# A change to a kernel

A Trainium2 kernel in raw Bass. Each change is traced through the code before it is run; then its result is given, and at the end why.

## The inputs

From the reference program:

~~~python
D_MODEL = 1024
BATCH = 1
SEQ = 2048
DEPTH = 2
RET_HEADS = 4
RET_QK_DIM = 64
RET_V_DIM = 128
RET_CHUNK = 128
MLA_HEADS = 4
MLA_Q_RANK = 384
MLA_KV_RANK = 256
MLA_NOPE_DIM = 128
MLA_ROPE_DIM = 64
MLA_V_DIM = 128
ATTN_BLOCK = 128
ROPE_DIM = 64
ROPE_BASE = 10000.0
CONV_WIDTH = D_MODEL
CONV_KERNEL = 31
EPS = 1e-6
RET_WIDTH = RET_HEADS * RET_V_DIM
MLA_WIDTH = MLA_HEADS * MLA_V_DIM
MIX_WIDTH = RET_WIDTH + MLA_WIDTH
EV_SPLITS = (RET_HEADS * RET_QK_DIM, RET_HEADS * RET_QK_DIM, RET_WIDTH, RET_WIDTH,
             MLA_Q_RANK, MLA_KV_RANK, MLA_ROPE_DIM, MLA_WIDTH)
EV_IN_WIDTH = 2 * RET_HEADS * RET_QK_DIM + 2 * RET_WIDTH + MLA_Q_RANK + MLA_KV_RANK + MLA_ROPE_DIM + MLA_WIDTH
OD_IN_WIDTH = 3 * CONV_WIDTH
N_EVEN = (DEPTH + 1) // 2
N_ODD = DEPTH // 2
kernel_name = 'hybrid_retention_mla_conformer_encoder'
~~~

The reference program's inputs, by name, type and shape:

~~~text
x: float32 [1, 2048, 1024]
c: float32 [1, 1024]
positions: int32 [1, 2048]
ada_w: float32 [2, 1024, 3072]
ada_b: float32 [2, 3072]
pre_g: float32 [2, 1024]
post_g: float32 [2, 1024]
ev_w_in: float32 [1, 1024, 2752]
ev_dec_f: float32 [1, 4]
ev_dec_b: float32 [1, 4]
ev_q_norm_g: float32 [1, 384]
ev_w_uq: float32 [1, 384, 768]
ev_kv_norm_g: float32 [1, 256]
ev_w_ukv: float32 [1, 256, 1024]
ev_w_out: float32 [1, 1024, 1024]
od_w_in: float32 [1, 1024, 3072]
od_b_in: float32 [1, 3072]
od_dw_w: float32 [1, 31, 1024]
od_dw_b: float32 [1, 1024]
od_ln_g: float32 [1, 1024]
od_ln_b: float32 [1, 1024]
od_w_out: float32 [1, 1024, 1024]
~~~

## The kernel

This version passes the check below. Parts that the changes do not touch are left out, as marked.

~~~python
import math
from contextlib import ExitStack
import concourse.bass as bass
from concourse import mybir
F32 = mybir.dt.float32
F32R = mybir.dt.float32r
I32 = mybir.dt.int32
ALU = mybir.AluOpType
ACT = mybir.ActivationFunctionType
AX = mybir.AxisListType
P = 128
D = 1024
S = 2048
# ... lines 14 to 17 left out
DK, DV = 64, 128
# ... lines 19 to 26 left out
BANK = 512
# ... lines 28 to 56 left out
def hold(eng, st, sem, value):
    eng.wait_ge(sem, value)
    if not isinstance(value, int):
        eng.sem_inc(st.held, 1)
# ... lines 61 to 65 left out
    def sem(name):
        taken.append(nc.alloc_semaphore(name=name))
        return taken[-1]
# ... lines 69 to 71 left out
    st = Store()
    def sb(name, shape, dt=F32):
        return ctx.enter_context(nc.sbuf_tensor(name, shape, dt))
    def sb_early(name, shape, dt=F32):
        return early.enter_context(nc.sbuf_tensor(name, shape, dt))
    st.const = sb("const", [P, C_FWD])
    st.cols = sb("cols", [P, K_END])
    st.silu_c = sb("silu_c", [P, KD])
    st.gain = sb("gain", [P, 2, KD])
    st.shift = sb("shift", [P, 2, KD])
    st.gate = [sb("gate0", [P, D])]
    st.q_w = sb("q_w", [P, H, 2])
    st.k_w = sb("k_w", [P, H, 2])
    st.c_w = sb("c_w", [P, 2, H])
    st.held = ctx.enter_context(nc.semaphore("held"))
    st.neg_half = sb("neg_half", [P, 8])
    st.tail = sb("tail", [P, 8])
    st.lg = sb("lg", [P, 2 * H])
    st.early_at = nc.sbuf_base
    st.cos = sb_early("cos", [P, NT, HALF])
    st.sin = sb_early("sin", [P, NT, HALF])
    st.table = sb_early("table", [P, C_END - C_FWD])
    st.decay = sb_early("decay", [P, H, P])
# ... lines 95 to 97 left out
    st.h_t = dram("h_t", [NT, P, D])
    st.ret_pack = dram("ret_pack", [NT, P, RP_END])
    st.mix = dram("mix", [S, D])
    st.q_t = dram("q_t", [H, P, S])
    st.k_t = dram("k_t", [H, P, S])
    st.qr_t = dram("qr_t", [H, ROPE, S])
    st.v = dram("v", [S, H * DV])
    st.mla_gate = dram("mla_gate", [S, H * DV])
    st.x1 = dram("x1", [S, D])
    st.conv = dram("conv", [KD, P, S])
    st.odd_gate = dram("odd_gate", [KD, P, S])
    return st
def setup(nc, st, const, cols, row, positions, turning, ada_w, layer, w, w_hi, w_lo, w_raw, w_in, xt, x_pieces, xn, ps_h, spare):
    with ExitStack() as ctx:
        def sb(name, shape, dt=F32):
            return ctx.enter_context(nc.sbuf_tensor(name, shape, dt))
        sem = counters(nc, ctx)
# ... lines 115 to 133 left out
        dec_ps = ctx.enter_context(nc.psum_tensor("dec_ps", [P, BANK], F32))
        mod_ps = ctx.enter_context(nc.psum_tensor("mod_ps", [P, BANK], F32))
        acc_ps = ctx.enter_context(nc.psum_tensor("acc_ps", [P, 2 * D], F32))
# ... lines 137 to 270 left out
        def _(dve):
# ... lines 272 to 332 left out
            step(dve.tensor_reduce(mods_pe[:], mod_ps[:, 0:2 * KD * NPE].rearrange("p (m k) -> p m k", k=NPE), AX.X, ALU.add))
            for m in range(4):
                dve.wait_ge(mod_turned, m + 1)
                ins = dve.tensor_reduce(mods[:, 4 * m:4 * m + 4], acc_ps[:, m * BANK:(m + 1) * BANK].rearrange("p (a b) -> p a b", b=P),
                                        AX.X, ALU.add)
# ... lines 338 to 345 left out
def project_retention(nc, st, x, xt, xn, ps_h, w_hi, w_lo, w_raw, w_in, h_hi, h_lo, pack, ahead, ada_w):
    with ExitStack() as ctx:
        def sb(name, shape, dt=F32):
            return ctx.enter_context(nc.sbuf_tensor(name, shape, dt))
        sem = counters(nc, ctx)
# ... lines 351 to 361 left out
        def bank(name):
            return ctx.enter_context(nc.psum_tensor(name, [P, BANK], F32))
        ps_h0, ps_h1 = ps_h
        ps_qk, ps_v, ps_g, ps_qf, ps_t, ps_kv = [
            bank(n) for n in ("ps_qk", "ps_v", "ps_g", "ps_qf", "ps_t", "ps_kv")]
# ... lines 367 to 687 left out
def project_mla(nc, st, w_in, w_uq, w_ukv, first_raw, h_hi, h_lo, h_lo_at, pack, places, kr_keep, early, k_in, q_in, begun):
    with ExitStack() as ctx:
        def sb(name, shape, dt=F32):
            return ctx.enter_context(nc.sbuf_tensor(name, shape, dt))
        sem = counters(nc, ctx)
# ... lines 693 to 726 left out
        def bank(name):
            return ctx.enter_context(nc.psum_tensor(name, [P, BANK], F32))
        ps_cq, ps_ckv, ps_mg, ps_s, ps_o, ps_tq, ps_tk, ps_tr = [
            bank(n) for n in ("ps_cq", "ps_ckv", "ps_mg", "ps_s", "ps_o", "ps_tq", "ps_tk", "ps_tr")]
# ... lines 731 to 746 left out
        s_done = sem("s_done")
# ... lines 748 to 972 left out
        def _(dve):
# ... lines 974 to 976 left out
            def tile(t, s, pair):
# ... lines 978 to 991 left out
                hold(dve, st, s_done, t + 1)
                for a, ps in enumerate((ps_s, ps_o)):
# ... lines 994 to 1005 left out
                for h in range(H):
                    ins = dve.bn_stats(stats[:, h, :], ps_o[:, h * DV:(h + 1) * DV])
# ... lines 1008 to 1019 left out
                for h in range(H):
                    ins = dve.tensor_scalar(mixr[s][:, h * DV:(h + 1) * DV], ps_o[:, h * DV:(h + 1) * DV],
# ... lines 1022 to 1030 left out
                z = ps_s[:, 0:H * ROPE].rearrange("p (h f) -> p h f", f=HALF)
# ... lines 1032 to 1075 left out
        def _(pe):
# ... lines 1077 to 1121 left out
            def tile(t, s, pair):
                pe.wait_ge(lo_ready, t + 1)
                first = t == 0
                if first:
# ... lines 1126 to 1135 left out
                for h in range(H):
                    r = slice((h % 2) * DK, (h % 2 + 1) * DK)
                    c = (h // 2) * P
                    mm = pe.matmul((ps_s, ps_o)[h % 2][:, c:c + P], pack[s][r, RP_K + c:RP_K + c + P],
                                   pack[s][r, RP_Q + c:RP_Q + c + P], start=True, stop=True)
                mm.then_inc(s_done, 1)
                pe.wait_ge(mg_out, t)
                if first:
# ... lines 1144 to 1152 left out
                for h in range(H):
                    pe.matmul(ps_o[:, h * DV:(h + 1) * DV], sd[:, h * P:(h + 1) * P],
                              pack[s][:, RP_V + h * DV:RP_V + (h + 1) * DV], start=True, stop=False)
                    mm = pe.matmul(ps_o[:, h * DV:(h + 1) * DV], pack[s][:, RP_QF + h * P:RP_QF + (h + 1) * P],
# ... lines 1157 to 1159 left out
                if first:
# ... lines 1161 to 1168 left out
                up(ps_s, uq_hi, uq_lo, NOPE + ROPE, NOPE, ROPE, QR // P, 0, qr_done)
# ... lines 1170 to 1186 left out
        src = kr_keep[a * ROPE:(a + 1) * ROPE, 2 * q * P:2 * (q + 1) * P].rearrange("p (n t) -> p n t", t=P)
        dve.wait_ge(begun.kr_hi, 4 * q + 2 * a + 2)
        high = kr_rows(tensor, rows, q, a).bitcast(F32)
        dve.tensor_tensor(kr_rows(begun.kr_same, 1, q, a), src, high, ALU.subtract).then_inc(begun.kr_ready, 1)
        dve.tensor_tensor(kr_rows(begun.kr_swap, 0, q, a), src, high, ALU.subtract).then_inc(begun.kr_ready, 1)
def k_high(act, begun, k_st, k_in, q):
    act.wait_ge(k_in[q], 16)
    act.activation(begun.k_hi[:, q * BANK:(q + 1) * BANK], k_st[:], ACT.Copy).then_inc(begun.khi_done, 1)
def k_low(pool, begun, k_st, q):
    c = slice(q * BANK, (q + 1) * BANK)
    pool.wait_ge(begun.khi_done, q + 1)
    pool.tensor_tensor(begun.k_lo[:, c], k_st[:], begun.k_hi[:, c].bitcast(F32), ALU.subtract).then_inc(begun.klo_done, 1)
def q_high(dve, begun, early, q_in):
    q_st, qr_st = early[0:2]
    dve.wait_ge(q_in, 48)
    dve.tensor_copy(begun.q_rot[0:ROPE, :], qr_st[0:ROPE, :])
    dve.tensor_copy(begun.q_high[ROPE:P, :], qr_st[ROPE:P, :]).then_inc(begun.rot_hi, 1)
    dve.tensor_copy(begun.q_hi[:], q_st[:]).then_inc(begun.qhi_done, 1)
def q_low(dve, begun, early):
    q_st, qr_st = early[0:2]
    dve.wait_ge(begun.rot_hi, 1)
    dve.tensor_tensor(begun.q_rot[ROPE:P, :], qr_st[ROPE:P, :], begun.q_high[ROPE:P, :].bitcast(F32),
                      ALU.subtract).then_inc(begun.rot_ready, 1)
    dve.wait_ge(begun.qhi_done, 1)
    dve.tensor_tensor(begun.q_lo[:], q_st[:], begun.q_hi[:].bitcast(F32), ALU.subtract).then_inc(begun.qlo_first, 1)
def first_scores(nc, ctx, base, early_at):
    KB = 1024
    f = Store()
    def at(name, offset, n):
        return nc.alloc_sbuf_tensor_at(name, [P, n], F32R, offset=offset)
    def sem(name):
        return ctx.enter_context(nc.semaphore(name))
    f.k_at, f.kr_at = base, early_at + 28 * KB
    f.k_hi, f.k_lo = at("k_hi0", base + 8 * KB, S), at("k_lo0", base + 16 * KB, S)
    f.kr_same, f.kr_swap = at("kr_same", f.kr_at, S), at("kr_swap", f.kr_at + 8 * KB, S)
    f.q_hi, f.q_lo, f.q_rot = [at(f"q_{n}0", f.kr_at + (16 + 4 * i) * KB, BANK) for i, n in enumerate(("hi", "lo", "rot"))]
    f.q_high = at("q_high0", f.kr_at + 26 * KB, BANK)
    f.khi_done, f.klo_done, f.kr_hi, f.kr_ready, f.rot_hi, f.rot_ready, f.qhi_done, f.qlo_first = [
        sem(n) for n in ("khi_done", "klo_done", "kr_hi", "kr_ready", "rot_hi", "rot_ready", "qhi_done", "qlo_first")]
    f.heads_stored = [sem(f"heads_stored{i}") for i in range(3)]
    f.rot_stored, f.k3_hi, f.k3_ready = [sem(n) for n in ("rot_stored", "k3_hi", "k3_ready")]
    f.rows_stored = sem("rows_stored")
    return f
def attention(nc, st, ada_w, acc, kr_keep, early_at, early, k_in, q_in, begun, w_out, w_raw, w_lo, mix, mix_in, xt, x, x_in, out_stored):
    with ExitStack() as ctx:
        def sb(name, shape, dt=F32):
            return ctx.enter_context(nc.sbuf_tensor(name, shape, dt))
        sem = counters(nc, ctx)
        QB = 4
        GQ = QB * P
        NG = H * S // GQ
        NK = S // P
        assert nc.sbuf_base == begun.k_at
        k1_hi = sb("k_hi1", [P, S], F32R)
        sb("first_place", [P, 2 * S])
        k_hi, k_lo = [begun.k_hi, k1_hi], [begun.k_lo, sb("k_lo1", [P, S], F32R)]
        sb("before_early", [P, (early_at - nc.sbuf_base) // 4])
        assert nc.sbuf_base == early_at
        sb("early_place", [P, 5 * BANK])
        q_st, qr_st, *k_st = early
        k_st.append(sb("k_st3", [P, BANK]))
        v_hi, v_lo = [sb(f"v_{x}", [P, NK, DV], F32R) for x in ("hi", "lo")]
        w_hi_at = (nc.sbuf_base + 31) // 32 * 32
        w_hi = nc.alloc_sbuf_tensor_at("wo_hi", [P, KD, D], F32R, offset=w_hi_at)
        pieces = [(k, slice(n * BANK, (n + 1) * BANK)) for n in range(2) for k in range(KD)]
        assert nc.sbuf_base == begun.kr_at
        sb("kr_place", [P, 2 * S])
        q_hi, q_lo, q_rot = [[one] for one in (begun.q_hi, begun.q_lo, begun.q_rot)]
        q_high = [begun.q_high]
        for name, pair in (("hi", q_hi), ("lo", q_lo), ("rot", q_rot)):
            sb(f"q_{name}_place", [P, GQ])
            if name == "rot":
                sb("q_high_place", [P, GQ])
            pair.append(sb(f"q_{name}1", [P, GQ], F32R))
        q_high.append(sb("q_high1", [P, GQ], F32R))
        probs = [[sb(f"probs{i}{b}", [P, S]) for b in range(QB)] for i in range(2)]
        pt_hi = [sb(f"pt_hi{i}", [P, GQ], F32R) for i in range(4)]
        pt_lo = [sb(f"pt_lo{i}", [P, GQ], F32R) for i in range(4)]
        v_st = [sb(f"v_st{i}", [P, QB, DV]) for i in range(QB)]
        o_t = sb("o_t", [P, GQ])
# ... lines 1267 to 1273 stand in the diff
        total = sb("total", [P, QB])
# ... lines 1275 to 1283 stand in the diff
        khi_done, klo_done, qhi_done, qlo_first = begun.khi_done, begun.klo_done, begun.qhi_done, begun.qlo_first
        rot_hi, rot_ready, kr_ready = begun.rot_hi, begun.rot_ready, begun.kr_ready
# ... lines 1286 to 1292 stand in the diff
        pt_done = sem("pt_done")
        pthi_done = sem("pthi_done")
        ptlo_done = sem("ptlo_done")
        pv_done = sem("pv_done")
        total_done = sem("total_done")
        inv_done = sem("inv_done")
        o_out = sem("o_out")
        o_turned = sem("o_turned")
        gate_in = sem("gate_in_sem")
        out_ready = sem("out_ready")
        ada_in = sem("next_ada_in")
        acc_done = sem("acc_done")
        wo_in = [sem(f"wo_in{j}") for j in range(2 * KD)]
        wohi_done = sem("wohi_done")
        ident = st.const[:, C_ID:C_ID + P]
        k_view = st.k_t.rearrange("h p (q t) -> h q p t", t=BANK)
        v_view = st.v.rearrange("(q b p) (h d) -> h q p b d", p=P, b=QB, d=DV)
        q_view = st.q_t.rearrange("h p (g t) -> h g p t", t=GQ)
        qr_view = st.qr_t.rearrange("h r (g t) -> h g r t", t=GQ)
        gate_view = st.mla_gate.rearrange("(g b p) (h d) -> h g p b d", p=P, b=QB, d=DV)
        mix_view = st.mix.rearrange("(g b p) (h d) -> h g p b d", p=P, b=QB, d=DV)
        ada_view = ada_w.rearrange("(k p) (a n) -> k a p n", p=P, a=4)
        block = ctx.enter_context(nc.Block())
        def over_groups(eng, group):
            for n in range(NG):
                group(n, n % 2, True, n > 0, n > 1)
            group(NG, 0, False, True, True)
            group(NG + 1, 1, False, False, True)
        def turned_in(n, b, values, write):
            if b > 0 and values:
                return n - 1, 4 * (b - 1)
            if b == 0 and write:
                return n - 2, NK - 4
            return None
        def left_over(n, b, values, write):
            if b < 2:
                return (n - 2, NK - 5 + 4 * b) if write else None
            return (n - 1, 4 * (b - 2) + 3) if values else None
        def w_steps(n, b):
            at = {(NG, 1): 0, (NG, 2): 4, (NG, 3): 8, (NG + 1, 0): 12}.get((n, b) if isinstance(n, int) else None)
            return [] if at is None else list(range(at, at + 4))
        def w_rest(eng, j):
            k, c = pieces[j]
            eng.wait_ge(wohi_done, j + 1)
            eng.tensor_tensor(w_lo[:, k, c], w_raw[:, k, c], w_hi[:, k, c].bitcast(F32), ALU.subtract)
# ... lines 1338 to 1344 stand in the diff
            return (n // QB + 1, n % QB) if b == 2 and n // QB + 1 < H else None
        def keys_split(h, q):
            return QB * h + q + (h == 0)
        def head_begins(n):
            return n % QB == 0
        @block.sync
        def _(sp):
            def load_k(h, q):
                sp.dma_start(k_st[q][:], k_view[h][q]).then_inc(k_in[q], 16)
            def load_v(h, q):
                sp.dma_start(v_st[q][:], v_view[h][q]).then_inc(v_in[q], 16)
            def load_q(m):
                sp.dma_start(q_st[:], q_view[m // QB][m % QB]).then_inc(q_in, 16)
                sp.dma_start(qr_st[0:ROPE, :], qr_view[m // QB][m % QB]).then_inc(q_in, 16)
                sp.dma_start(qr_st[ROPE:P, :], qr_view[m // QB][m % QB]).then_inc(q_in, 16)
            def group(n, s, score, values, write):
                if isinstance(n, int) and n == NG:
                    sp.wait_ge(s_done, 16 * NG)
                    for (k, c), arrived in zip(pieces[:KD], wo_in[:KD]):
                        sp.dma_start(w_raw[:, k, c], w_out[k * P:(k + 1) * P, c]).then_inc(arrived, 16)
                for b in range(QB):
                    if b == 0 and score and not last(n, 1):
                        if isinstance(n, int) and n == 0:
                            sp.wait_ge(qlo_first, 1)
                        hold(sp, st, q_ready, n + 1)
                        hold(sp, st, rot_ready, n + 1)
                        load_q(n + 1)
                    if b % 2 == 0 and score:
                        sp.wait_ge(acc_done, 2 * n + b // 2)
                        sp.dma_start(ada[:], ada_view[n // 2][2 * s + b // 2]).then_inc(ada_in, 16)
                    if score and head_begins(n):
                        h = n // QB
                        if h > 0:
                            sp.wait_ge(vlo_done, QB * (h - 1) + b + 1)
                        load_v(h, b)
                        if h + 1 < H:
                            if h > 0:
                                sp.wait_ge(klo_done, keys_split(h, b))
                            load_k(h + 1, b)
                    if b == 1 and write:
                        if not isinstance(n, int) or n > 2:
                            hold(sp, st, out_stored, 16 * (n - 2))
                        sp.dma_start(gate[:], gate_view[(n - 2) // QB][(n - 2) % QB]).then_inc(gate_in, 16)
                    if b == 3 and write:
                        hold(sp, st, out_ready, n - 1)
                        sp.dma_start(mix_view[(n - 2) // QB + H][(n - 2) % QB], gate[:]).then_inc(out_stored, 16)
                    if isinstance(n, int) and n == NG and b == 1:
                        for (k, c), arrived in zip(pieces[KD:], wo_in[KD:]):
                            sp.dma_start(w_raw[:, k, c], w_out[k * P:(k + 1) * P, c]).then_inc(arrived, 16)
                        sp.wait_ge(q_ready, NG)
                        sp.wait_ge(rot_ready, NG)
                        sp.wait_ge(klo_done, keys_split(H - 1, QB - 1))
                        sp.wait_ge(out_stored, 16 * (NG - 3))
                        for i in range(2):
                            sp.dma_start(mix[i][:], st.mix[i * P:(i + 1) * P, :]).then_inc(mix_in[i], 16)
                        sp.dma_start(xt[:], x[0:P, :]).then_inc(x_in, 16)
            stored = 2 * H * (S // BANK) - 1
            for i in range(3):
                sp.wait_ge(begun.heads_stored[i], 16 * ((stored + 2 - i) // 3))
            sp.wait_ge(begun.rot_stored, 16 * NT)
            sp.wait_ge(begun.rows_stored, 48 * NT)
            over_groups(sp, group)
        @block.scalar
        def _(act):
            def split_k(h, q):
                act.wait_ge(k_in[q], 16 * (h + (q < QB - 1)))
                act.activation(k_hi[h % 2][:, q * BANK:(q + 1) * BANK], k_st[q][:], ACT.Copy).then_inc(khi_done, 1)
            def exps(n, s, b, kb):
                if kb == 0:
                    act.wait_ge(bias_ready, 4 * n + b + 1)
                    if not isinstance(n, int) or n >= 2:
                        act.wait_ge(pt_done, 16 * (n - 1))
                        act.wait_ge(total_done, n - 1)
                act.activation(probs[s][b][:, kb * BANK:(kb + 1) * BANK], bank_of(n, b, kb), ACT.Exp, bias=bias[b % 2][:],
                               scale=SCALE, accum_out=sums[s][:, b, kb:kb + 1]).then_inc(exp_done, 1)
            def turn_hi(m, kt):
# ... lines 1421 to 1427 stand in the diff
                    act.wait_ge(wo_in[j], 16)
                    if j == 0:
                        act.wait_ge(s_done, 16 * NG)
                    if k == KD - 1:
                        act.wait_ge(pt_done, 16 * (NG - 1))
                    act.activation(w_hi[:, k, c], w_raw[:, k, c], ACT.Copy).then_inc(wohi_done, 1)
            def group(n, s, score, values, write):
                for b in range(QB):
                    turned = turned_in(n, b, values, write)
                    for i in range(4):
                        if b > 0 and score:
                            exps(n, s, b - 1, i)
                        if b == 0 and values:
                            exps(n - 1, 1 - s, 3, i)
                        if i == 0 and left_over(n, b, values, write):
                            turn_hi(*left_over(n, b, values, write))
                            w_piece(n, b, 0)
                    if turned:
                        for i in range(2):
                            turn_hi(turned[0], turned[1] + i)
                            w_piece(n, b, 1 + i)
                    if b == 1 and write:
# ... lines 1450 to 1456 stand in the diff
                        split_k(*next_keys(n, b))
                    if turned:
                        turn_hi(turned[0], turned[1] + 2)
                    w_piece(n, b, 3)
            over_groups(act, group)
        @block.gpsimd
        def _(pool):
            def split_k(h, q):
                pool.wait_ge(khi_done, keys_split(h, q))
                c = slice(q * BANK, (q + 1) * BANK)
                pool.tensor_tensor(k_lo[h % 2][:, c], k_st[q][:], k_hi[h % 2][:, c].bitcast(F32), ALU.subtract).then_inc(klo_done, 1)
            def split_v(h, q):
                pool.wait_ge(vhi_done, QB * h + q + 1)
                c = slice(q * QB, (q + 1) * QB)
                pool.tensor_tensor(v_lo[:, c, :], v_st[q][:], v_hi[:, c, :].bitcast(F32), ALU.subtract).then_inc(vlo_done, 1)
            def split_q(m, sl):
                hold(pool, st, qhi_done, m + 1)
                pool.tensor_tensor(q_lo[sl][:], q_st[:], q_hi[sl][:].bitcast(F32), ALU.subtract).then_inc(q_ready, 1)
            def group(n, s, score, values, write):
                for b in range(QB):
                    if score and next_keys(n, b):
                        split_k(*next_keys(n, b))
                    if b < 2 and values and head_begins(n - 1):
                        split_v((n - 1) // QB, b + 2)
                    if b >= 2 and score and head_begins(n):
                        split_v(n // QB, b - 2)
                    if score and not last(n, 1):
                        if b == 1:
                            split_q(n + 1, 1 - s)
                    for j in w_steps(n, b):
                        if j % 4 != 3:
                            w_rest(pool, j)
            pool.sem_inc(q_ready, 1)
            over_groups(pool, group)
        @block.vector
        def _(dve):
            def split_v(h, q):
                dve.wait_ge(v_in[q], 16 * (h + 1))
                if h > 0:
                    dve.wait_ge(pv_done, 16 * (QB * h - 1) + 4 * q + 4)
                dve.tensor_copy(v_hi[:, q * QB:(q + 1) * QB, :], v_st[q][:]).then_inc(vhi_done, 1)
            def split_q(m, sl):
                hold(dve, st, q_in, 48 * (m + 1))
                if not (isinstance(m, int) and m < 2):
                    hold(dve, st, s_done, 16 * (m - 1))
                dve.tensor_copy(q_rot[sl][0:ROPE, :], qr_st[0:ROPE, :])
                dve.tensor_copy(q_high[sl][ROPE:P, :], qr_st[ROPE:P, :]).then_inc(rot_hi, 1)
                dve.tensor_copy(q_hi[sl][:], q_st[:]).then_inc(qhi_done, 1)
# ... lines 1505 to 1521 stand in the diff
                    turned = turned_in(n, b, values, write)
                    if left_over(n, b, values, write):
                        turn_lo(*left_over(n, b, values, write))
                    if b % 2 and score:
                        at = 2 * s + b // 2
                        dve.wait_ge(ada_in, 16 * (2 * n + b // 2 + 1))
                        part = slice(at * AQ, (at + 1) * AQ)
                        if n < 2:
                            dve.tensor_scalar(acc[:, part], ada[:], st.silu_c[:, 0:1], None, ALU.mult).then_inc(acc_done, 1)
                        else:
                            dve.wait_ge(acc_done, 2 * n + b // 2 - 3)
                            dve.scalar_tensor_tensor(acc[:, part], ada[:], st.silu_c[:, n // 2:n // 2 + 1],
                                                     acc[:, part], ALU.mult, ALU.add).then_inc(acc_done, 1)
                    for i in range(2):
# ... lines 1536 to 1543 stand in the diff
                            turn_lo(turned[0], turned[1] + 2)
                        if b == 1 and i == 0 and values:
                            hold(dve, st, exp_done, 16 * n)
                            dve.tensor_reduce(total[:], sums[1 - s][:], AX.X, ALU.add).then_inc(total_done, 1)
                            hold(dve, st, total_done, n)
                            dve.reciprocal(inv[1 - s][:], total[:]).then_inc(inv_done, 1)
                    if b < 2 and values and head_begins(n - 1):
                        split_v((n - 1) // QB, b + 2)
                    if b >= 2 and score and head_begins(n):
                        split_v(n // QB, b - 2)
                    if score and not last(n, 1) and b == 1:
                        split_q(n + 1, 1 - s)
                    for j in w_steps(n, b)[3:]:
                        w_rest(dve, j)
                    if b == 2 and write:
                        hold(dve, st, o_turned, n - 1)
                        hold(dve, st, gate_in, 16 * (n - 1))
                        hold(dve, st, inv_done, n - 1)
                        for qb in range(QB):
                            ins = dve.scalar_tensor_tensor(gate[:, qb, :], ps_o[s][:, qb * P:(qb + 1) * P], inv[s][:, qb:qb + 1],
                                                           gate[:, qb, :], ALU.mult, ALU.mult)
                        ins.then_inc(out_ready, 1)
            over_groups(dve, group)
        @block.tensor
        def _(pe):
            def scores(n, s, b, kb):
                if b == 0 and head_begins(n):
                    if n == 0 and kb == QB - 1:
                        pe.wait_ge(begun.k3_ready, 1)
                    else:
                        pe.wait_ge(klo_done, keys_split(n // QB, kb))
                if isinstance(n, int) and n == 0 and b == 0:
                    pe.wait_ge(qlo_first, 1)
                    pe.wait_ge(kr_ready, 4 * kb + 4)
                if b == 0 and kb == 0:
                    pe.wait_ge(q_ready, n + 1)
                    pe.wait_ge(rot_ready, n + 1)
                if first(n):
                    if b >= 2:
                        pe.wait_ge(exp_done, 4 * (b - 2) + kb + 1)
                elif isinstance(n, int) and n == 1 and b == 0:
                    pe.wait_ge(exp_done, 4 * (QB - 2) + kb + 1)
                else:
                    pe.wait_ge(exp_done, 16 * n + 4 * b + kb - 3)
                q, k = slice(b * P, (b + 1) * P), slice(kb * BANK, (kb + 1) * BANK)
                dst = bank_of(n, b, kb)
                hs = n // QB % 2
                pe.matmul(dst, q_lo[s][:, q], k_hi[hs][:, k], start=True, stop=False)
                pe.matmul(dst, q_hi[s][:, q], k_lo[hs][:, k], start=False, stop=False)
                pe.matmul(dst, q_rot[s][:, q], kr_swap[:, k], start=False, stop=False)
                pe.matmul(dst, q_hi[s][:, q], k_hi[hs][:, k], start=False, stop=False)
            def high_scores(n, s, b):
                q = slice(b * P, (b + 1) * P)
                for kb in range(QB):
                    k = slice(kb * BANK, (kb + 1) * BANK)
                    if kb % 2 == 0:
                        mm = pe.matmul(bank_of(n, b, kb), q_rot[s][0:ROPE, q], kr_same[0:ROPE, k], start=False, stop=True)
                    else:
                        mm = pe.matmul(bank_of(n, b, kb), q_high[s][ROPE:P, q], kr_swap[ROPE:P, k], start=False, stop=True)
                    mm.then_inc(s_done, 1)
            def turn(m, sl, kt):
                if kt == 0:
                    pe.wait_ge(exp_done, 16 * (m + 1))
                if not (isinstance(m, int) and 16 * m + kt < 2):
                    pe.wait_ge(ptlo_done, 16 * m + kt - 1)
                for qb in range(QB):
                    mm = pe.transpose(ps_pt[kt % 2][:, qb * P:(qb + 1) * P], probs[sl][qb][:, kt * P:(kt + 1) * P], ident)
                mm.then_inc(pt_done, 1)
            def values_of(m, sl, kt):
                pe.wait_ge(ptlo_done, 16 * m + kt + 1)
                if kt % 4 == 0 and head_begins(m):
# ... lines 1615 to 1623 stand in the diff
                    def turn_next(i):
                        if turned:
                            turn(turned[0], s if b == 0 else 1 - s, turned[1] + i)
                    def values_next(d):
                        if turned and turned[1] + d >= 0:
                            values_of(turned[0], s if b == 0 else 1 - s, turned[1] + d)
                        elif b == 1 and write and d < 0:
                            values_of(n - 2, s, NK + d)
                    if score:
                        scores(n, s, b, 0)
                        turn_next(0)
                        scores(n, s, b, 1)
                        turn_next(1)
                        scores(n, s, b, 2)
                        scores(n, s, b, 3)
                        high_scores(n, s, b)
                        values_next(-2)
                        values_next(-1)
                        turn_next(2)
                        values_next(0)
                        turn_next(3)
                        values_next(1)
                    else:
                        for i in range(4):
                            turn_next(i)
                            values_next(i - 2)
                    if b == 1 and write:
                        pe.wait_ge(o_out, n - 1)
                        for qb in range(QB):
                            mm = pe.transpose(ps_o[s][:, qb * P:(qb + 1) * P], o_t[:, qb * P:(qb + 1) * P], ident)
                        mm.then_inc(o_turned, 1)
            over_groups(pe, group)
        return w_hi, w_hi_at
def even_out(nc, st, x, acc, h_all, w_hi, w_lo, low, high, ps_a, ps_b, xn, xt1, wp, wp_src, mix, mix_in, xt0, x_in, out_stored):
    with ExitStack() as ctx:
        def sb(name, shape, dt=F32):
            return ctx.enter_context(nc.sbuf_tensor(name, shape, dt))
        sem = counters(nc, ctx)
        xt = [xt0, xt1]
        m_hi = [low.take(f"m_hi{i}", [P, D], F32R) for i in range(2)]
        m_lo0 = low.take("m_lo0", [P, D], F32R)
        ssy, msy, ry, ssx, msx, rx = small = [st.tail[:, i:i + 1] for i in range(6)]
        sq = high.take("sq_e", [P, D])[:]
        m_lo = [m_lo0, high.take("m_lo1", [P, D], F32R)]
        post = high.take("post", [P, D])
        scale1 = high.take("scale_e", [P, KD])
        mods = high.take("mods_e", [P, 2 * KD])
        x1 = [acc[:, i * D:(i + 1) * D] for i in range(2)]
        ps_y = [ps_a[:, 0:D], ps_b[:, 0:D]]
        ps_m = ps_a[:, D:2 * D]
        ps_x = ps_b[:, D:2 * D]
        wp_raw, wp_hi, wp_lo = wp
        row_in = sem("row_in")
        bias_in = sem("bias_in")
        bias_done = sem("bias_done")
        mod_turned = sem("mod_turned_e")
        mod_step = sem("mod_step")
        gate_done = sem("gate_done_e")
        gate_ready = sem("gate_ready")
        wp_in = sem("wp0_in")
        wphi_done = sem("wp0hi_done")
        m_turned = sem("m_turned")
        mhi_done = sem("mhi_done")
        mlo_done = sem("mlo_done")
        y_done = sem("y_done")
        ssy_done = sem("ssy_done")
        msy_done = sem("msy_done")
        ry_done = sem("ry_done")
        yn_done = sem("yn_done")
        x1_done = sem("x1_done")
        x1_stored = [sem(f"x1_stored{i}") for i in range(2)]
        ssx_done = sem("ssx_done")
        msx_done = sem("msx_done")
        rx_done = sem("rx_done")
        xn_done = sem("xn_done")
        x_turned = sem("x_turned")
        h_done = sem("h_done")
        ident = st.const[:, C_ID:C_ID + P]
        ones = st.const[:, C_ONE:C_ONE + P]
        mix_tiles = st.mix.rearrange("(n p) d -> n p d", p=P)
# ... lines 1704 to 1716 left out
        def _(sp):
# ... lines 1718 to 1727 left out
            def tile(t, s, pair, first, ahead):
# ... lines 1729 to 1746 left out
        def _(act):
# ... lines 1748 to 1764 left out
            def tile(t, s, pair, first, ahead):
                if ahead:
                    split_mix(t + 1, 1 - s)
                if first:
# ... lines 1769 to 1776 left out
                if not first and ahead:
# ... lines 1778 to 1784 left out
        def _(pool):
# ... lines 1786 to 1790 left out
            def tile(t, s, pair, first, ahead):
                if not first:
# ... lines 1793 to 1803 left out
        def _(dve):
# ... lines 1805 to 1807 left out
            def tile(t, s, pair, first, ahead):
                if not ahead:
                    return
                if not first:
# ... lines 1812 to 1818 left out
                if not first:
# ... lines 1820 to 1822 left out
            def reduce_mods(a):
                dve.wait_ge(mod_turned, a + 1)
                dve.tensor_reduce(mods[:, a * KD:(a + 1) * KD], ps_x.rearrange("p (k b) -> p k b", b=P), AX.X, ALU.add)\
# ... lines 1826 to 1846 left out
        def _(pe):
# ... lines 1848 to 1861 left out
            def tile(t, s, pair, first, ahead):
# ... lines 1863 to 1865 left out
                if not first:
                    pe.wait_ge(yn_done, t - 1)
                for n in range(2):
# ... lines 1869 to 1874 left out
                    if first and n == 0:
# ... lines 1876 to 1883 left out
                if first:
# ... lines 1885 to 1904 left out
        def sb(name, shape, dt=F32):
            return ctx.enter_context(nc.sbuf_tensor(name, shape, dt))
        sem = counters(nc, later)
# ... lines 1908 to 1925 left out
        for c, before in ((2, whole(G, 0)[0:3]), (3, whole(G, 0)[3:4]), (4, whole(G, 1)), (5, whole(G, 2)[0:3]),
                          (6, whole(G, 2)[3:4]), (7, whole(G, 3))):
# ... lines 1928 to 2324 left out
    def sem(name):
        return ctx.enter_context(nc.semaphore(name))
# ... lines 2327 to 2364 left out
def odd_out(nc, st, w_hi, w_lo, o, ps_a):
    with ExitStack() as ctx:
        sem = counters(nc, ctx)
# ... lines 2368 to 2494 left out
        def _(pe):
# ... lines 2496 to 2507 left out
            def tile(t, s, pair, ahead):
# ... lines 2509 to 2513 left out
                first = isinstance(t, int) and t == 0
                if not first:
# ... lines 2516 to 2519 left out
                for n in range(2):
                    c = slice(n * BANK, (n + 1) * BANK)
                    for k in range(KD):
                        if first and n == 0:
# ... lines 2524 to 2528 left out
                    if first and n == 0:
# ... lines 2530 to 2560 left out
def hybrid_trunk(nc, consts, columns, rows, positions, x, ada_w, ev_w_in, ev_w_uq, ev_w_ukv, ev_w_out,
                 od_w_in, od_w_out, out):
    with ExitStack() as ctx:
        early = ExitStack()
        st = open_store(nc, ctx, early)
        st.rows = rows
# ... lines 2567 to 2584 left out
        ps_h = [weights.enter_context(nc.psum_tensor(f"ps_h{i}", [P, BANK], F32)) for i in range(2)]
# ... lines 2586 to 2637 left out
        ps_a, ps_b = [ctx.enter_context(nc.psum_tensor(n, [P, 4 * BANK], F32)) for n in ("ps_a", "ps_b")]
# ... lines 2639 to 2675 left out
~~~

## The check

Each version is built for the chip and then run in the instruction-level simulator with its race detector on. The run must end, and the outputs must be finite and agree with the reference within bounds. A version can fail by a data race, a semaphore race, a deadlock, NaN or inf, wrong values, a read of memory that it has not written, or a refusal by the build. The simulator fills memory that was never written with NaN and refuses most reads of bytes that still belong to an earlier tile.

## Change 1, to the kernel above

~~~diff
--- before.py
+++ after.py
@@ -1267,7 +1267,6 @@
         gate = sb("gate_in", [P, QB, DV])
         AQ = 3 * D // 4
         ada = sb("ada2", [P, AQ])
-        mx = sb("mx", [P, QB])
         m1 = sb("m1", [P, 1])
         bias = [sb(f"bias{i}", [P, 1]) for i in range(2)]
         sums = [sb(f"sums{i}", [P, QB, QB]) for i in range(2)]
@@ -1275,9 +1274,9 @@
         inv = [sb(f"inv{i}", [P, QB]) for i in range(2)]
         def bank(name):
             return ctx.enter_context(nc.psum_tensor(name, [P, BANK], F32))
-        ps_s = [bank(f"ps_s{i}") for i in range(4)]
-        ps_pt = [bank(f"ps_pt{i}") for i in range(2)]
-        ps_o = [bank(f"ps_ot{i}") for i in range(2)]
+        ps_all = [ctx.enter_context(nc.psum_tensor(n, [P, QB * BANK], F32)) for n in ("ps_scores", "ps_turned")]
+        banks = [[four[:, i * BANK:(i + 1) * BANK] for i in range(QB)] for four in ps_all]
+        ps_s, ps_pt, ps_o = banks[0], banks[1][0:2], banks[1][2:4]
         v_in = [sem(f"v_in{i}") for i in range(QB)]
         vhi_done = sem("vhi_done")
         vlo_done = sem("vlo_done")
@@ -1286,7 +1285,6 @@
         kr_same, kr_swap = begun.kr_same, begun.kr_swap
         q_ready = sem("q_ready")
         s_done = sem("scores_done")
-        max_done = sem("max_done")
         m1_done = sem("m1_done")
         bias_ready = sem("bias_ready")
         exp_done = sem("exp_done")
@@ -1338,7 +1336,7 @@
         def first(n):
             return isinstance(n, int) and n == 0
         def bank_of(n, b, kb):
-            return (ps_pt + ps_o)[kb][:] if first(n) and b % 2 else ps_s[kb][:]
+            return banks[1 if first(n) and b % 2 else 0][kb]
         def last(n, k):
             return n + k >= NG
         def next_keys(n, b):
@@ -1421,7 +1419,7 @@
                 act.wait_ge(pt_done, 16 * m + kt + 1)
                 if not (isinstance(m, int) and 16 * m + kt < 4):
                     act.wait_ge(pv_done, 16 * m + kt - 3)
-                act.activation(pt_hi[kt % 4][:], ps_pt[kt % 2][:], ACT.Copy).then_inc(pthi_done, 1)
+                act.activation(pt_hi[kt % 4][:], ps_pt[kt % 2], ACT.Copy).then_inc(pthi_done, 1)
             def w_piece(n, b, i):
                 for j in w_steps(n, b)[i:i + 1]:
                     k, c = pieces[j]
@@ -1450,7 +1448,7 @@
                         act.wait_ge(pv_done, 16 * (n - 1))
                         if not isinstance(n, int) or n > 2:
                             act.wait_ge(o_turned, n - 2)
-                        act.activation(o_t[:], ps_o[s][:], ACT.Copy).then_inc(o_out, 1)
+                        act.activation(o_t[:], ps_o[s], ACT.Copy).then_inc(o_out, 1)
                     if score and next_keys(n, b):
                         if head_begins(n) and values:
                             act.wait_ge(s_done, 16 * n)
@@ -1505,17 +1503,16 @@
                 hold(dve, st, rot_hi, m + 1)
                 dve.tensor_tensor(q_rot[sl][ROPE:P, :], qr_st[ROPE:P, :], q_high[sl][ROPE:P, :].bitcast(F32),
                                   ALU.subtract).then_inc(rot_ready, 1)
-            def block_max(n, b, kb):
-                hold(dve, st, s_done, 16 * n + 4 * b + kb + 1)
-                dve.tensor_reduce(mx[:, kb:kb + 1], bank_of(n, b, kb), AX.X, ALU.max).then_inc(max_done, 1)
             def block_bias(n, b):
-                hold(dve, st, max_done, 16 * n + 4 * b + 4)
-                dve.tensor_reduce(m1[:], mx[:], AX.X, ALU.max).then_inc(m1_done, 1)
+                dve.wait_ge(s_done, 16 * n + 4 * b + 4)
+                dve.wait_ge(bias_ready, 4 * n + b)
+                four = ps_all[1 if first(n) and b % 2 else 0]
+                dve.tensor_reduce(m1[:], four[:], AX.X, ALU.max).then_inc(m1_done, 1)
                 hold(dve, st, m1_done, 4 * n + b + 1)
                 dve.tensor_scalar(bias[b % 2][:], m1[:], -SCALE, None, ALU.mult).then_inc(bias_ready, 1)
             def turn_lo(m, kt):
                 hold(dve, st, pthi_done, 16 * m + kt + 1)
-                dve.tensor_tensor(pt_lo[kt % 4][:], ps_pt[kt % 2][:], pt_hi[kt % 4][:].bitcast(F32),
+                dve.tensor_tensor(pt_lo[kt % 4][:], ps_pt[kt % 2], pt_hi[kt % 4][:].bitcast(F32),
                                   ALU.subtract).then_inc(ptlo_done, 1)
             def group(n, s, score, values, write):
                 for b in range(QB):
@@ -1536,8 +1533,6 @@
                         if turned:
                             turn_lo(turned[0], turned[1] + i)
                     for i in range(4):
-                        if score:
-                            block_max(n, b, i)
                         if i == 3 and score:
                             block_bias(n, b)
                         if i == 3 and turned:
@@ -1615,9 +1610,9 @@
                     pe.wait_ge(vlo_done, m + kt // 4 + 1)
                 if kt == 0 and not (isinstance(m, int) and m < 2):
                     pe.wait_ge(out_ready, m - 1)
-                pe.matmul(ps_o[sl][:], v_lo[:, kt, :], pt_hi[kt % 4][:], start=kt == 0, stop=False)
-                pe.matmul(ps_o[sl][:], v_hi[:, kt, :], pt_lo[kt % 4][:], start=False, stop=False)
-                pe.matmul(ps_o[sl][:], v_hi[:, kt, :], pt_hi[kt % 4][:], start=False, stop=kt == NK - 1).then_inc(pv_done, 1)
+                pe.matmul(ps_o[sl], v_lo[:, kt, :], pt_hi[kt % 4][:], start=kt == 0, stop=False)
+                pe.matmul(ps_o[sl], v_hi[:, kt, :], pt_lo[kt % 4][:], start=False, stop=False)
+                pe.matmul(ps_o[sl], v_hi[:, kt, :], pt_hi[kt % 4][:], start=False, stop=kt == NK - 1).then_inc(pv_done, 1)
             def group(n, s, score, values, write):
                 for b in range(QB):
                     turned = turned_in(n, b, values, write)
~~~

### Trace

1. Hunks in order.
   - Hunk 1 drops `mx`, [P, 4] F32.
   - Hunk 2 replaces eight one-bank PSUM tensors with `ps_scores` and `ps_turned`, each [P, 2048] F32, and makes `ps_s`, `ps_pt`, `ps_o` lists of slices.
   - Hunk 3 drops semaphore `max_done`.
   - Hunk 4 makes `bank_of` return `banks[...][kb]`.
   - Hunks 5, 6 and part of 7 drop `[:]` on `ps_pt` and `ps_o`.
   - Hunk 7 removes `block_max` and gives `block_bias` one reduce over four banks into `m1`, behind waits on `s_done` and `bias_ready`.
   - Hunk 8 removes the `block_max` calls.
   - Hunk 9 drops `[:]` in three matmuls.

2. Does losing `mx` move anything at a fixed place? `assert nc.sbuf_base == begun.k_at`, the `early_at` assert and the `begun.kr_at` assert all stand before `o_t`, and `w_hi_at` is taken before `kr_place`. `mx` came after all of them. Only small tensors after it can shift, by 16 bytes plus any padding, and they are addressed by name. No printed line still reads `mx` or waits on `max_done`; both uses were inside the removed lines.

3. Does the PSUM fit? Each new tensor is 2048 × 4 = 8192 bytes per partition, which is 4 banks. Two take 16 KiB, the whole PSUM, just as 4 + 2 + 2 banks did before. Since the old version already filled all eight, nothing else can be live here. Slice i starts at byte 2048·i, so each matmul output of 512 columns stays in one bank. `banks[1][0:2]` is pt, `banks[1][2:4]` is o, so `bank_of` for odd blocks of group 0 yields pt0, pt1, o0, o1, the same mapping as `(ps_pt + ps_o)[kb]`.

4. Are slices of slices usable? `ps_pt[kt % 2][:, qb * P:(qb + 1) * P]` indexes an AP that already has a column offset. `k_view[h][q]` does AP indexing twice, and `ps_x = ps_b[:, D:2 * D]` is an AP that is then rearranged. Passing an AP with no `[:]` is how `bank_of`'s result was always consumed. These expressions hold.

5. Is the new reduce legal? Its input is one PSUM tensor, 2048 contiguous fp32 elements per partition, and its output is `m1` [P, 1] in SBUF. The Trainium skill's page Advanced Engine Details and Errata says trn2 allows one instruction to read multiple PSUM banks. `reduce_mods` in `even_out` already reduces `ps_x`, 1024 columns over two banks. The maximum over 2048 values equals the maximum of the four block maxima, so the value is unchanged.

6. Are all four banks written when the reduce starts? `high_scores` increments `s_done` once per kb, so block (n, b) ends at 16n+4b+4. For (0,0) the wait is 4; for (0,1) it is 8, over `ps_turned`; for (5,2) it is 92; for (15,3) it is 256. The Trainium skill's TensorE page says matmuls start and complete in program order, so the fourth increment covers the other three. Only PE raises this semaphore. The matmuls of `scores` fill the full 512 columns of every bank, so no unwritten column is read.

7. Can PE write one of the four banks while DVE reads them? This is the serious question, since the reduce now holds every bank to the end.
   - Group 0: block 1 goes to `ps_turned` while block 0 is reduced in `ps_scores`. Block 2 returns to `ps_scores` after `exp_done` reaches 4·0+kb+1, so at least 1. The first Exp waits `bias_ready` ≥ 1, which comes after `m1_done` 1, hence after the whole reduce.
   - Block 3 into `ps_turned`: `exp_done` ≥ 5+kb, after bias (0,1).
   - (1,0) into `ps_scores`: `exp_done` ≥ 9+kb, after bias (0,2).
   - (1,1): 16+4+0-3 = 17, the first Exp of (1,0), after bias (1,0). A middle case, (5,2): 80+8-3 = 85, the first Exp of (5,1), again behind its bias.
   
   Every overwrite is therefore behind the full four-bank read.

8. Can ACT collide with the reduce in a bank? Exps of block (n, b) need `bias_ready` ≥ 4n+b+1, later than their own reduce. Exps of the preceding block in the same banks are what PE waited for: for (5,2), kb=3 needs `exp_done` ≥ 88, all of (5,1). In group 0 the neighbouring block sits in the other tensor. First use of `ps_turned` for transposes is `turn(0, ., 0)`, which waits `exp_done` ≥ 16, so blocks 1 and 3 have been reduced and read. First values follow on the same PE queue.
   From then on `ps_all[0]` is the only tensor reduced, disjoint from pt and o banks. No bank collision appears.

9. What about `m1` reuse? `tensor_scalar` of block b-1 reads `m1` and raises `bias_ready` to 4n+b; the next reduce waits exactly 4n+b. For (0,0) that is 0; for (0,1) it is 1; for (1,0) it is 4; for (15,3) it is 63. The count is met by an earlier DVE instruction, so no self-wait. The read of `m1` after writing waits `m1_done` 4n+b+1.

10. Does `bias[b % 2]` lose protection? Its last readers are the Exps of two blocks before. For (0,2), `s_done` 12 needs kb=3 scores, behind `exp_done` 4, all of (0,0). For (0,3): 8. For (1,0): 12, all of (0,2). For (2,0): 32. The surviving wait on the fourth count carries what the four waits carried.

11. Other orders that leaned on the removed instructions: `total` and `inv`. The reduce into `total` in group n waits `exp_done` 16n, whose Exps waited `bias_ready` 4n, raised by DVE in group n-1 at b=3, after that group's reciprocal and after its b=2 gate multiply. `m1` and bias instructions there follow them in DVE's strict FIFO. The order of reuse is retained without `block_max`. `turn_lo` reaches `pt_lo` reuse through `pthi_done`, which ACT raises after `pv_done` ≥ 16m+kt-3; `split_q` and `split_v` keep their own waits on `s_done` and `pv_done`.

12. Can a cycle form? At b=1, i=0 DVE now meets the total reduce before any `s_done` wait of that block. It needs 16n Exps, and ACT issues the last four at b=0 of group n with bias already given in group n-1. `block_bias` stays at i=3 before `turn_lo(.., turned[1] + 2)`, and PE issues `high_scores` before `turn_next(2)`. The first two `turn_lo` calls precede the bias, while PE's two turns precede `high_scores`. The added `bias_ready` wait looks only backward. In NG and NG+1, `score` is False and nothing new is issued.

13. `hold` became `wait_ge` for two waits. `over_groups` feeds Python ints, and `hold` touches `st.held` only for a value that is not an int, so nothing else changes.

14. Weighing: no fault was found. The riskiest new access is the four-bank reduce against the next block's matmuls; it is closed by `pe.wait_ge(exp_done, 16 * n + 4 * b + kb - 3)` and its two group-0 and group-1 variants, together with `act.wait_ge(bias_ready, 4 * n + b + 1)`. What remains is how the builder treats nested slices at column offsets, where similar uses stand in the kernel. The forecast is a pass.

Verdict before the run: it passes the check (chance of passing: 92 in 100).

### Result

The version passed the check. It also gave the right result on a Trainium2 chip.

## Why change 1 passed

A near version failed with a data race:

~~~text
RaceCondition: Single-core race (core 0)
WRITE(m1) without proper synchronization with prior op READ(m1) which is DVE instruction #720, but this WRITE is only synchronized with DVE instructions through #719.
Prior Instruction I-7480 : DVE TensorScalarPtr wait:S[m1_done]>=1 out=[dt.float32@bias0_set:[[1, 128], [1, 1]]] in=[dt.float32@m1_set:[[1, 128], [1, 1]], -0.07216878364870322] op0=AluOpType.mult reverse0=False op1=AluOpType.bypass reverse1=False apply_transpose=False is_tensor_scalar_addr=False is_scalar_tensor_tensor=False is_tensor_tensor_scan=False negate_second_output=False  update:S[bias_ready]++1
[cut]
~~~

From that version to this one:

~~~diff
--- before.py
+++ after.py
@@ -1506,4 +1506,5 @@
             def block_bias(n, b):
                 dve.wait_ge(s_done, 16 * n + 4 * b + 4)
+                dve.wait_ge(bias_ready, 4 * n + b)
                 four = ps_all[1 if first(n) and b % 2 else 0]
                 dve.tensor_reduce(m1[:], four[:], AX.X, ALU.max).then_inc(m1_done, 1)
~~~

The easiest place to break is the reuse of `m1`. Each `block_bias` writes `m1` with the four-bank `tensor_reduce`, and the `tensor_scalar` behind it reads `m1` and raises `bias_ready`. The next reduce writes `m1` again. `dve.wait_ge(bias_ready, 4 * n + b)` orders that write after the previous block's read: block (0,1) waits for 1, block (15,3) for 63.

The near version lacks only this line. Its message names a WRITE of `m1` against the read by DVE instruction #720, whose `TensorScalarPtr` waits `m1_done` >= 1 and updates `bias_ready`; the write is ordered only through #719. The writer is likely the reduce of block (0,1), and #719 likely the first reduce, known complete through `m1_done`. Neither is printed by name.

The rule comes from the message: a place later on the DVE queue does not order a write after an earlier read; a wait or an explicit drain must cover that read. In the kernel before the change, `hold(dve, st, max_done, 16 * n + 4 * b + 4)` did so, because the `block_max` reduces that raised `max_done` came after the previous `tensor_scalar` on DVE. Removing them removed that cover.

The wider PSUM read is also safe: PE overwrites these banks only after Exps that waited for the block's `bias_ready`.

The trace in hindsight. The forecast was right. Step 9 decided it: it names the previous `tensor_scalar` as reader of `m1` and checks the counts 0, 1, 4 and 63. Step 14 ranks the four-bank PSUM read as the riskiest access; the near run shows that the `m1` wait is indispensable. Step 13 is false in "`hold` became `wait_ge` for two waits": only the `s_done` wait did. The `max_done` hold was removed, and the `bias_ready` wait is new. Step 11 rests partly on "DVE's strict FIFO", which by the message orders no accesses by itself; the `exp_done` and `bias_ready` waits it also cites carry that case. The pass settles step 14's doubt on nested slices with column offsets. No step rested on left-out lines.

To carry over. When a change merges or removes same-engine instructions together with their semaphore, check each small buffer reused nearby, here `m1`: find which remaining wait covers its last read before the next write, since DVE queue order does not satisfy the race detector.
